# A change to a kernel

A Trainium2 kernel in Tile. Each change is traced through the code before it is run; then its result is given, and at the end why.

## The inputs

From the reference program:

~~~python
D_MODEL = 1024
BATCH = 1
SEQ = 1024
DEPTH = 1
N_META = 16
CHUNK = 64
META_PAD = (-N_META) % CHUNK
GLA_H = 4
GLA_DK = D_MODEL // 2 // GLA_H
GLA_DV = D_MODEL // GLA_H
GLA_LR = 16
GLA_TAU = 16.0
ML_H = 4
ML_DK = D_MODEL // 2 // ML_H
ML_DV = D_MODEL // ML_H
ML_CONV = 4
ML_F_BIAS = 3.0
D_FF = ((8 * D_MODEL // 3) + 127) // 128 * 128
FFN_CONV = 3
EPS = 1e-6
GLA_QK = GLA_H * GLA_DK
GLA_V = GLA_H * GLA_DV
ML_QK = ML_H * ML_DK
ML_V = ML_H * ML_DV
IN_SIZES = (GLA_QK, GLA_QK, GLA_V, GLA_V, GLA_LR,
            ML_QK, ML_QK, ML_V, ML_V, ML_H, ML_H,
            D_MODEL, D_MODEL)
N_IN = sum(IN_SIZES)
kernel_name = 'hybrid_gla_mlstm_convffn_meta'
_drawn_inputs = setup_inputs
def setup_inputs(seed: int = 0) -> dict:
    key = jax.random.key(seed)
    ks = jax.random.split(key, 24)
    nrm = lambda k, shape, s: jax.random.normal(k, shape, jnp.float32) * s
    f_off = sum(IN_SIZES[:10])
    b_in = nrm(ks[4], (DEPTH, N_IN), 0.02)
    b_in = b_in.at[:, f_off:f_off + ML_H].add(ML_F_BIAS)
    return {
        'x': jax.random.normal(ks[0], (BATCH, SEQ, D_MODEL), jnp.float32),
        'meta': nrm(ks[1], (N_META, D_MODEL), 1.0),
        'norm_mix': 1.0 + nrm(ks[2], (DEPTH, D_MODEL), 0.02),
        'w_in': nrm(ks[3], (DEPTH, D_MODEL, N_IN), D_MODEL ** -0.5),
        'b_in': b_in,
        'gla_w_gate': nrm(ks[5], (DEPTH, GLA_LR, GLA_QK), GLA_LR ** -0.5),
        'gla_b_gate': nrm(ks[6], (DEPTH, GLA_QK), 0.02),
        'gla_norm': 1.0 + nrm(ks[7], (DEPTH, GLA_DV), 0.02),
        'ml_conv_w': nrm(ks[8], (DEPTH, ML_CONV, 2 * ML_QK), ML_CONV ** -0.5),
        'ml_conv_b': nrm(ks[9], (DEPTH, 2 * ML_QK), 0.02),
        'ml_norm': 1.0 + nrm(ks[10], (DEPTH, ML_V), 0.02),
        'w_branch_gla': nrm(ks[11], (DEPTH, GLA_V, D_MODEL), GLA_V ** -0.5),
        'w_branch_ml': nrm(ks[12], (DEPTH, ML_V, D_MODEL), ML_V ** -0.5),
        'w_out': nrm(ks[13], (DEPTH, D_MODEL, D_MODEL), D_MODEL ** -0.5),
        'norm_ffn': 1.0 + nrm(ks[14], (DEPTH, D_MODEL), 0.02),
        'ffn_w_up': nrm(ks[15], (DEPTH, D_MODEL, 2 * D_FF), D_MODEL ** -0.5),
        'ffn_conv_w': nrm(ks[16], (DEPTH, FFN_CONV, 2 * D_FF), FFN_CONV ** -0.5),
        'ffn_conv_b': nrm(ks[17], (DEPTH, 2 * D_FF), 0.02),
        'ffn_w_down': nrm(ks[18], (DEPTH, D_FF, D_MODEL), D_FF ** -0.5),
        'norm_final': 1.0 + nrm(ks[19], (D_MODEL,), 0.02),
    }
def setup_inputs(seed=0):
    import zlib
    import numpy as np
    out = dict(_drawn_inputs(seed))
    spreads = {}
    factors = {'norm_mix': 3.16,
     'gla_b_gate': 8.0,
     'gla_norm': 8.0,
     'ml_conv_b': 64.0,
     'ml_norm': 64.0,
     'norm_ffn': 11.501,
     'ffn_conv_b': 11.531,
     'norm_final': 8.065}
    for name, (base, spread) in spreads.items():
        noise = np.random.default_rng([zlib.crc32(name.encode()), seed]).standard_normal(out[name].shape)
        drawn = base * np.exp(spread * noise) if base else spread * noise
        out[name] = __import__('jax').numpy.asarray(drawn.astype(out[name].dtype))
    for name, factor in factors.items():
        out[name] = (out[name] * factor).astype(out[name].dtype)
    return out
~~~

## The kernel

This version passes the check below. Parts that the changes do not touch are left out, as marked.

~~~python
from contextlib import ExitStack, nullcontext
from itertools import chain, islice
import concourse.bass as bass
import concourse.tile as tile
from concourse import mybir
from concourse._compat import with_exitstack
from concourse.masks import make_identity
F32 = mybir.dt.float32
F32R = mybir.dt.float32r
U8 = mybir.dt.uint8
AF = mybir.ActivationFunctionType
OP = mybir.AluOpType
PSUM = bass.MemoryType.PSUM
DRAM = bass.MemoryType.DRAM
P = 128
D = 1024
NM = 16
SEQ = 1024
T = NM + SEQ
NK = D // P
NP = SEQ + 2
T0 = NM - 2
NC = SEQ // P
H = 4
# ... lines 25 to 38 left out
def hybrid_kernel(ctx, tc, x, meta, norm_mix, w_in, b_in, gla_w_gate, gla_b_gate, gla_norm,
# ... lines 40 to 48 left out
    def hp(n):
        return tc.high_priority(offset=max(1, min(n, tc.cur_priority - floor[0])))
# ... lines 51 to 53 left out
    wp = wctx.enter_context(tc.tile_pool(name="wp", bufs=3))
# ... lines 55 to 105 left out
    PRI_W, PRI_E, PRI_Q, PRI_D, PRI_N, PRI_RAW = 2500, 2500, 600, 600, 400, 100
# ... lines 107 to 146 left out
    def proj_v(us, bB, slot, lo, done=lambda c, pt: None, groups=tuple((c,) for c in range(NC + 1))):
# ... lines 148 to 151 left out
        at = [(us[k // ks], k % ks) for k in range(NK)]
# ... lines 153 to 155 left out
        def product(c, k):
            t0 = NM + P * (c - 1)
            wH, wL = U.got[at[k][0]]
            x_ = ((xH, wH), (xH, wL), (xL, wH)) if c else ((xM, wH), (xM, wL))
            cols = slice(t0, t0 + P) if c else slice(48 * k, 48 * k + P)
            for i, (a, w) in enumerate(x_):
                nc.tensor.matmul(pts[c][:, :n], a[:, k, cols] if c else a[:, cols], w[:, at[k][1], :],
                                 start=(k == 0 and i == 0), stop=(k == NK - 1 and i == len(x_) - 1))
# ... lines 164 to 204 left out
    def v_units(s):
# ... lines 206 to 209 left out
        for k0, nk in ((0, 3), (3, 3), (6, 2)):
            parts = [(slice(0, DV), wsrc(w_in, k0, nk, O_GV, DV))]
            parts += [(slice(DV + p0, DV + p0 + n), wsrc(w_in, k0, nk, off, n)) for p0, off, n in SMALL]
            uv[0].append(U.add(parts, [P, nk, DV + NS], f"gv0_{k0}"))
# ... lines 214 to 234 left out
    def rows(dst, ap, off, n):
        small.append((dst, bass.AP(tensor=ap.tensor, offset=ap.offset + off, ap=[[P, n], [1, P]])))
# ... lines 237 to 239 left out
    at, nrow = [], 0
    for ap, off, n in segs:
        rows(va[nrow:nrow + n, :], ap, off, n)
        at.append(nrow)
# ... lines 244 to 247 left out
    for p0, off, n in SMALL:
        small.append((bsm[p0:p0 + n], bass.AP(tensor=b_in.tensor, offset=b_in.offset + off, ap=[[1, n], [1, 1]])))
# ... lines 250 to 273 left out
    def norm_x(i):
# ... lines 275 to 278 left out
        junk = xs.tile([P, D], F32, name=f"xj{i}", tag="of", bufs=1)
        nc.scalar.activation(junk[:n, :D], xt[:n, :D], AF.Square, accum_out=ss[:n])
        with hp(40):
# ... lines 282 to 287 left out
        for g in range(2):
# ... lines 289 to 293 left out
            for j in range(4):
                k = 4 * g + j
                turned.append(nc.tensor.transpose(tp[:, j, :n], xt[:n, k * P:(k + 1) * P], ident[:n, :n]))
# ... lines 297 to 304 left out
    def idle(n, w=256):
        with tc.issue_after(turned[-1].ins) if turned else nullcontext():
# ... lines 307 to 312 left out
    for g in range(2):
        turned.append(nc.tensor.matmul(gmix[:, 512 * g:512 * (g + 1)], ones, grow[:, 512 * g:512 * (g + 1)], start=True, stop=True))
# ... lines 315 to 370 left out
    rsc = dram.tile([2, H, T], F32, name="rsc")
# ... lines 372 to 403 left out
    def v_early():
        t = wp.tile([P, T], F32, name="v0a", tag="gst", bufs=1)[:, :4 * DV].rearrange("p (i n) -> p i n", n=DV)
        u = gp.tile([P, 2, NA], F32, name="v0b", tag="SA").rearrange("p a b -> p (a b)")[:, :4 * DV]
# ... lines 407 to 425 left out
        def done(c, pt):
            z = zs[c] = gp.tile([P, NS], F32, name=f"z{c}", tag="z", bufs=6)
            with hp(PRI_E):
# ... lines 429 to 459 left out
        at = lrs[4:8].rearrange("h (a b) -> h a b", b=w)
# ... lines 461 to 475 left out
    def load_r(s):
        heads[s]["r"] = []
        for j in range(2):
            r = hd.tile([P, T], F32, name=f"r{s}_{j}", tag="r", bufs=2)[:, :NP]
            nc.sync.dma_start(r, rdr[2 * s + j])
            heads[s]["r"].append(r)
# ... lines 482 to 492 left out
    def small_rows():
# ... lines 494 to 514 left out
        mp = chunks(m[:, NM - 1:NM - 1 + SEQ])[:, :, 0:1].to_broadcast([4, NC, P])
# ... lines 516 to 546 left out
    def post(s, o, om, sc, ncols):
# ... lines 548 to 552 left out
        if s < 3:
            ahead[s + 1].append(level(s + 1, 2))
# ... lines 555 to 558 left out
        for j in range(2):
# ... lines 560 to 575 left out
            oH = hd.tile([P, T], F32R, name=f"oH{s}_{j}", tag=("of", "oH")[j], bufs=1)[:, :NP]
            nc.scalar.activation(oH, r, AF.Copy)
            nc.vector.tensor_tensor(r, r, oH.bitcast(F32), OP.subtract)
            nc.sync.dma_start(osc[g, "H"][2 * h + j], oH.bitcast(F32))
            nc.sync.dma_start(osc[g, "L"][2 * h + j], r)
# ... lines 581 to 585 left out
    def decay(s):
        la = wtile(f"la{s}")
        pre = []
        for t0, n in TH_ALL:
            pt = ps.tile([P, 512], F32, name=f"pre{s}_{t0}", tag="s", bufs=3)
            decays["pre"] = nc.tensor.matmul(pt[:, :n], wg[:, P * s:P * (s + 1)], raw_s[:3 * NM, t0:t0 + n], start=True, stop=True)
            pre.append((pt[:, :n], slice(t0, t0 + n)))
# ... lines 593 to 596 left out
        if s == 0:
            with tc.issue_after(last.ins):
                last = nc.scalar.add_instruction(mybir.InstLoadActFuncSet(act_func_set_id=EXP_LN, name=nc.get_next_instruction_name()))
        with tc.issue_after(last.ins):
# ... lines 601 to 605 left out
    def level(s, b, between=None):
# ... lines 607 to 612 left out
        n = SEQ // (2 * b)
# ... lines 614 to 627 left out
        else:
# ... lines 629 to 633 left out
            nc.scalar.activation(pk[:, :SEQ], pk[:, :SEQ], AF.Exp, scale=1.0 / 16)
            for e, k, _ in early:
                nc.gpsimd.tensor_tensor(e, e, k, OP.mult)
        with tc.issue_after(between().ins) if between else nullcontext():
# ... lines 638 to 641 left out
    def gla(s):
# ... lines 643 to 647 left out
        Ac = [An[:, c // 2, :] if c % 2 else A[:, c, :] for c in range(NC)]
        def scores_diagonal():
            for g in range(2):
# ... lines 651 to 654 left out
                mark = nc.vector.copy_predicated(An if g else A.rearrange("p (i c) t -> p i c t", c=2)[:, :, 0, :],
                                                 lmask[0][:, None, :].to_broadcast([P, 4, P]), pt)
            return mark
        def turn():
            pt = ps.tile([P, 4, P], F32, name=f"sct{s}", tag="s", bufs=3)
            nc.tensor.matmul(pt, flip, A.rearrange("p (i c) t -> p i c t", c=2)[:, :, 1, :], start=True, stop=True)
# ... lines 661 to 666 left out
        def scores_large(pk, b):
            m = 64 // b
            pt = products(pk, b)
            for c in range(2):
                A2 = An if c else A.rearrange("p (i c) t -> p i c t", c=2)[:, :, 0, :]
# ... lines 672 to 675 left out
        def scores_small(pk, b):
            pt = products(pk, b)
            dst = A.rearrange("p (i c) (n h w) -> p i (c n) h w", c=2, h=2, w=b)[:, :, :, 1, :]
# ... lines 679 to 684 left out
        pks = ahead.pop(s, [])
        for b in LEVELS[len(pks):]:
            pks.append(level(s, b, (lambda: scores_small(pks.pop(0), b // 4)) if b > 2 else None))
            yield 2.3
        rows = small_rows() if s == 3 else iter(())
# ... lines 690 to 693 left out
        scores_large(pks.pop(0), 32)
        def rows_step(mark):
            with tc.issue_after(mark.ins), tc.issue_after(diagonal.ins):
                next(rows, None)
        rows_step(mark)
        yield 1.0
        pk = pks.pop(0)
        kh = wtile(f"kh{s}")
        bl = chunks(bcv)[:, :, P - 1:P]
        be = hd.tile([P, NC + 1], F32, name=f"be{s}", tag="be", bufs=2)
# ... lines 704 to 709 left out
        with tc.issue_after(small[0].ins):
# ... lines 711 to 723 left out
        nc.scalar.activation(qh[:, :SEQ], bcv, AF.Exp, scale=1.0 / 16)
        with tc.issue_after(diagonal.ins):
            nc.vector.tensor_tensor(qh[:, :SEQ], qh[:, :SEQ], qv, OP.mult)
        KT = hd.tile([P, T], F32, name=f"KT{s}", tag="of", bufs=1)
# ... lines 728 to 771 left out
        for c2 in range(NC // 2):
# ... lines 773 to 775 left out
            for i in range(2):
                c = 2 * c2 + i
                st.append(S)
                if c < NC - 1:
                    Sn = state(f"S{s}_{c}")
                    with hp(PRI_E):
# ... lines 782 to 804 left out
        for w in post(s, o, om[:, :DV], sc, [cc(C_GN + j) for j in range(2)]):
            yield w
            next(rows, None)
        for _ in rows:
            yield 0.5
    def mlstm(s):
# ... lines 811 to 815 left out
        nc.sync.dma_start(MB[:, :SEQ], rowb(rsc, h * T + NM, SEQ))
        WB = wtile(f"WB{s}")
        nc.sync.dma_start(WB[:, :SEQ], rowb(rsc, (H + h) * T + NM, SEQ))
# ... lines 819 to 824 left out
        kc = conv(hh["k"], 4 + h, "A", f"kc{s}")
# ... lines 826 to 828 left out
        with tc.issue_after(decays["rows"].ins):
# ... lines 830 to 837 left out
        nc.scalar.activation(wt[:, :SEQ], wt[:, :SEQ], AF.Exp, scale=-1.0)
        gp = hd.tile([P, NC], F32, name=f"gp{s}", tag="dl", bufs=2)
        nc.vector.tensor_copy(gp, chunks(WB[:, :SEQ])[:, :, P - 1])
        yield
        KT = hd.tile([P, T], F32, name=f"KT{s}", tag="of", bufs=1)
# ... lines 843 to 865 left out
        nc.vector.scalar_tensor_tensor(WB[:, :SEQ], qv, QS, WB[:, :SEQ], OP.mult, OP.mult)
# ... lines 867 to 920 left out
    for _ in kq_proj(0):
# ... lines 922 to 925 left out
    gp = gp_ctx.enter_context(tc.tile_pool(name="gp", bufs=1, side="right", reuse_waits="tile"))
    for tag, n in (("oA", 2), ("oB", 1), ("SA", 1), ("SB", 1), ("A22", 1)):
# ... lines 928 to 930 left out
    for p in range(2):
        n = (W0, W1)[p]
        for kk in range(2):
# ... lines 934 to 937 left out
            ra, rc, t12 = temp("ra", "oA", 2), temp("rc", "oB"), temp("t12", "SB")
            t34 = temp("t34", "A22")
# ... lines 940 to 942 left out
            nc.vector.tensor_tensor(t12[:, 0], rc[:, 0], ra[:, 0], OP.subtract)
            nc.vector.tensor_tensor(t34[:, 0], rc[:, 1], rc[:, 0], OP.subtract)
            nc.vector.tensor_tensor(t12[:, 1], rc[:, 1], t12[:, 0], OP.subtract)
            nc.vector.tensor_tensor(t34[:, 1], ra[:, 1], t12[:, 1], OP.subtract)
            for r0, t in ((0, t12), (8, t34)):
# ... lines 948 to 950 left out
    for _ in v_early():
# ... lines 952 to 954 left out
        for _ in merge_gate(j):
# ... lines 956 to 958 left out
    psG = psG_ctx.enter_context(tc.tile_pool(name="psG", bufs=1, space=PSUM, reuse_waits="tile"))
    for b in ("Y0", "Z0", "X1", "Y1", "Z1", "V0", "V1", "X0"):
# ... lines 961 to 965 left out
    def block_weights(q):
        off = GP[q][0]
        rg = wp.tile([P, NK, P], F32, name=f"gg{q}", tag="wr", bufs=2)
        nc.sync.dma_start(rg, wsrc(w_in, 0, NK, off, P))
        ru = wp.tile([P, NK, P], F32, name=f"gu{q}", tag="wr", bufs=2)
# ... lines 971 to 977 left out
        a["A11"], a["A12"] = two(rg, "A1")
        yield
        sa = gp.tile([P, NK, P], F32, name=f"gSA{q}", tag="SA")
        nc.vector.tensor_tensor(sa[:, 0:4], ru[:, 0:4], ru[:, 4:8], OP.add)
        nc.vector.tensor_tensor(sa[:, 4:8], rg[:, 0:4], ru[:, 0:4], OP.subtract)
        a["S1"], a["S3"] = two(sa, "SA")
        yield
        sb = gp.tile([P, NK, P], F32, name=f"gSB{q}", tag="SB")
        nc.vector.tensor_tensor(sb[:, 0:4], sa[:, 0:4], rg[:, 0:4], OP.subtract)
# ... lines 987 to 989 left out
        t = gp.tile([P, NK, P], F32R, name=f"gA22_{q}", tag="A22")
        a["A22"] = t[:, 0:4], t[:, 4:8]
# ... lines 992 to 996 left out
    X_ROWS = {"B11": (0, T0), "B21": (4, T0), "B22": (4, T0 + 512)}
    T_ROWS = {"T1": 0, "T2": 4, "T3": 8, "T4": 12}
    def gate_product(out, q, p, aname, bname, start, stop):
        aH, aL = GA[q][aname]
        n = (W0, W1)[p]
        for k in range(4):
# ... lines 1003 to 1007 left out
            for j, (a, b) in enumerate(((aH, bh), (aH, bl), (aL, bh))):
                nc.tensor.matmul(out[:, :n], a[:, k, :], b, start=start and k == 0 and j == 0,
                                 stop=stop and k == 3 and j == 2, skip_group_check=True)
    gout, first = {}, []
    def gate_piece(q, p):
        n, at = (W0, W1)[p], W0 * p
        V, X, Y, Z = (psG.tile([P, 512], F32, name=f"g{b}{q}_{p}", tag=f"{b}{p}") for b in "VXYZ")
# ... lines 1015 to 1020 left out
        e1, e2 = (oB[:, i, 256 * p:256 * p + 256] for i in range(2))
        h2 = slice(n - 256, n)
        gate_product(V, q, p, "A12", "B21", True, True)
        gate_product(X, q, p, "A11", "B11", True, True)
        with hp(PRI_E):
            nc.scalar.activation(g1, V[:, :n], AF.Copy)
            first.append(nc.vector.tensor_tensor(g1, X[:, :n], g1, OP.add))
        yield
        gate_product(Y, q, p, "S1", "T1", True, True)
        gate_product(Z, q, p, "S3", "T3", True, True)
        yield
        gate_product(X, q, p, "S2", "T2", False, True)
        with hp(PRI_E):
            nc.scalar.activation(u2, X[:, :n], AF.Copy)
            nc.vector.tensor_tensor(e2, Y[:, h2], u2[:, h2], OP.add)
            nc.vector.tensor_tensor(e2, Z[:, h2], e2, OP.add)
        yield
        gate_product(Y, q, p, "S4", "B22", False, True)
        gate_product(Z, q, p, "A22", "T4", False, True)
        with hp(PRI_E):
            nc.vector.tensor_tensor(e1, Y[:, h2], u2[:, h2], OP.add)
            nc.vector.tensor_tensor(g2, Z[:, :n], u2, OP.add)
        func, c = GP[q][3:]
        for i, e, g in ((1, e2, g2), (0, e1, g1)):
# ... lines 1045 to 1047 left out
    def gate_store(q):
        _, dst, i = GP[q][:3]
        oA, oB = gout.pop(q)
# ... lines 1051 to 1056 left out
    def weights_step(q):
        if q < len(GP):
            with hp(PRI_W if q == 0 else 1), tc.issue_after(first[0].ins) if q == 1 else nullcontext():
                next(gw[q])
# ... lines 1061 to 1063 left out
    V_PRODUCTS = {1: {"X": ("B11", "A11"), "V": ("B21", "A12"), "Y": ("T1", "S1"), "Z": ("T3", "S3")},
                  2: {"X": ("T2", "S2"), "Y": ("B22", "S4"), "Z": ("T4", "A22")}}
    V_OPS, V_BIAS, V_OUT, V_U2, V_RAW = {}, {}, {}, {}, {}
    def v_fetch(i):
# ... lines 1068 to 1073 left out
        raw = wp.tile([P, 2, 2 * DV], F32, name=f"vr{i}", tag="wr", bufs=2)
        nc.sync.dma_start(raw, w_in[:, off:off + 2 * DV].rearrange("(h k p) n -> p h k n", h=2, p=P)[:, :, k])
        a11, a12, a21, a22 = raw[:, 0, :DV], raw[:, 1, :DV], raw[:, 0, DV:], raw[:, 1, DV:]
        t = gp.tile([P, 2, DV], F32, name=f"vs{i}", tag="SA")
        h, l = (wp.tile([P, 4, DV], F32R, name=f"v{x}{i}", tag="w" + x) for x in "HL")
        def split(j, src):
            n = src.shape[1]
            nc.scalar.activation(h[:, j:j + n], src, AF.Copy)
            nc.vector.tensor_tensor(l[:, j:j + n], src, h[:, j:j + n].bitcast(F32), OP.subtract)
        nc.vector.tensor_tensor(t[:, 0], a21, a22, OP.add)
        if ph == 1:
            nc.vector.tensor_tensor(t[:, 1], a11, a21, OP.subtract)
            split(0, raw[:, :, :DV])
            names = ("A11", "A12", "S1", "S3")
            split(2, t)
            V_OPS[i] = {x: (h[:, j], l[:, j]) for j, x in enumerate(names)}
        else:
            nc.vector.tensor_tensor(t[:, 0], t[:, 0], a11, OP.subtract)
            nc.vector.tensor_tensor(t[:, 1], a12, t[:, 0], OP.subtract)
            split(0, t)
            split(2, raw[:, :, DV:])
            V_OPS[i] = {x: (h[:, j], l[:, j]) for j, x in enumerate(("S2", "S4", "A21", "A22"))}
            V_RAW[i] = raw[:, :, :DV]
    def v_product(i, t, b):
# ... lines 1098 to 1108 left out
        for j, (a, w) in enumerate(((xh, wh), (xh, wl), (xl, wh))):
            opens = ph == 1 and k == 0 and j == 0
            with tc.issue_after(V_OPEN[b, t % 2].ins) if opens and t > 1 else nullcontext():
                mm = nc.tensor.matmul(out, a, w, start=opens and t < 2, stop=k == 3 and j == 2, skip_group_check=True)
            if opens and t < 2:
                V_OPEN[b, t % 2] = mm
    V_BANKS, V_OPEN = {}, {}
    def v_meta(i):
# ... lines 1117 to 1120 left out
        with hp(1):
            nc.scalar.activation(m[:, 0:2], V_RAW[i], AF.Copy)
            nc.vector.tensor_tensor(m[:, 2:4], V_RAW[i], m[:, 0:2].bitcast(F32), OP.subtract)
        for h in range(2):
            c0 = 48 * (4 * h + k)
            for a, ws in enumerate(((m[:, h], m[:, 2 + h]), V_OPS[i][("A21", "A22")[h]])):
                for j, w in enumerate(ws):
                    opens = k == 0 and h == 0 and j == 0
                    with tc.issue_after(V_OPEN["m"].ins) if opens and a else nullcontext():
                        mm = nc.tensor.matmul(V_BANKS["m"][:, DV * a:DV * (a + 1)], xM[:, c0:c0 + P], w,
                                              start=opens and a == 0, stop=k == 3 and h == 1 and j == 1,
                                              skip_group_check=True)
                    if opens and a == 0:
                        V_OPEN["m"] = mm
    def v_bank(b, t):
        return V_BANKS[b, t % 2][:, DV * (t // 2):DV * (t // 2 + 1)]
    def v_first(s, t):
        tag, bufs = (("oA", 2), ("oA", 2), ("oB", 1), ("A22", 1))[t]
        o = V_OUT[s, t] = gp.tile([P, 2, 2, DV], F32, name=f"vo{s}_{t}", tag=tag, bufs=bufs)
        bias = V_BIAS[s][:, :DV]
        with hp(PRI_E):
            nc.vector.tensor_tensor(o[:, 0, 0], v_bank("X", t), bias, OP.add)
            nc.scalar.activation(o[:, 1, 1], v_bank("Y", t), AF.Copy)
            nc.vector.tensor_tensor(o[:, 0, 0], v_bank("V", t), o[:, 0, 0], OP.add)
            nc.vector.tensor_tensor(o[:, 1, 1], v_bank("Z", t), o[:, 1, 1], OP.add)
    def v_second(s, t):
        o = V_OUT[s, t]
        with hp(PRI_E):
            u = V_U2[s]
            nc.vector.tensor_tensor(u, v_bank("X", t).unsqueeze(1).to_broadcast([P, 2, DV]),
                                    V_BIAS[s].rearrange("p (a n) -> p a n", a=2), OP.add)
            nc.vector.tensor_tensor(o[:, 0, 1], v_bank("Y", t), u[:, 0], OP.add)
            nc.vector.tensor_tensor(o[:, 1, 0], v_bank("Z", t), u[:, 1], OP.add)
# ... lines 1154 to 1156 left out
    def v_meta_out(s):
        pt = V_BANKS["m"]
        lo = gp.tile([NM, 2 * DV], F32, name=f"vlo{s}", tag="SA")
        with hp(PRI_E):
# ... lines 1161 to 1165 left out
    for _ in range(4):
        weights_step(0)
    behind = None
    for q in range(len(GP)):
        for p in range(2):
            g = gate_piece(q, p)
            next(g)
            if p == 1:
                weights_step(q + 1)
            next(g)
            if p == 1:
                weights_step(q + 1)
            if behind:
                next(behind)
# ... lines 1180 to 1183 left out
            if q == 0 and p == 1:
                with tc.issue_after(last.ins):
                    masks(gp)
            next(g)
            behind = g
    next(behind)
    gate_store(len(GP) - 1)
    i = 0
    while i < len(V_STEPS):
# ... lines 1193 to 1197 left out
        with hp(1):
# ... lines 1199 to 1212 left out
        with hp(1):
# ... lines 1214 to 1224 left out
    hd = heads_ctx.enter_context(tc.tile_pool(name="hd", bufs=1, side="right", reuse_waits="tile"))
    ps = heads_ctx.enter_context(tc.tile_pool(name="ps", bufs=1, space=PSUM, reuse_waits="tile"))
    for tag, w, n in (("oH", T, 1), ("of", T, 1), ("k1", T + 3, 1), ("junk", DV, 1), ("om", DV + 1, 1), ("raw", T, 1),
                      ("r", T, 2), ("S", DV + 1, 4), ("w", T, 5)):
        for i in range(n):
            t = hd.tile([P, w], F32R if tag == "raw" else F32, name=f"{tag}_{i}", tag=tag, bufs=n)
            if tag == "raw":
                raw_s, raw_f = t, t.bitcast(F32)
                with hp(PRI_RAW):
# ... lines 1234 to 1243 left out
    A = hd.tile([P, NC, P], F32, name="A", tag="A", bufs=1)
    nc.gpsimd.memset(A, 0.0)
    tcol = hd.tile([P, NC + 1, 4, 4], F32, name="tcol")
    side, credit, gap = [], 0.0, 5.0
    def advance():
        nonlocal gap
        while side:
            s, n, gen = side[0]
            try:
                next(gen)
# ... lines 1254 to 1256 left out
            except StopIteration:
                side.pop(0)
# ... lines 1259 to 1271 left out
    def load_og():
        t = {"H": xH, "L": xL}
# ... lines 1274 to 1277 left out
    def branch_gla(j):
# ... lines 1279 to 1285 left out
        for k, i in order:
# ... lines 1287 to 1290 left out
            if k == NK - 1:
                with hp(PRI_E):
# ... lines 1293 to 1298 left out
    for s in range(8):
        if s == 0:
            decay(0)
        side.append([s, 0, (gla if s < 4 else mlstm)(s)])
        if s == 0:
            kq1 = kq_proj(1)
            with tc.issue_after(decays["pre"].ins):
                w1 = next(kq1)
# ... lines 1307 to 1339 left out
    r2 = r2_ctx.enter_context(tc.tile_pool(name="r2", bufs=1, side="right", reuse_waits="tile"))
# ... lines 1341 to 1346 left out
    def prod3(u, X, kouter, name, between=None):
# ... lines 1348 to 1352 left out
        XH, XL = X
# ... lines 1354 to 1365 left out
    yg = [r2.tile([P, T], F32, name=f"yg{j}", tag=f"Y{j}")[:, :NP] for j in range(NK)]
# ... lines 1367 to 1369 left out
    for p in "HL":
        t = [r2.tile([P, 2, 4 * W0], F32R, name=f"om{p}{i}", tag=f"O{p}{i}") for i in range(3)]
        om_[p] = [t[k // 2][:, k % 2, :NP] for k in range(6)]
        om_[p] += [r2.tile([P, T], F32R, name=f"om{p}3{x}", tag=f"O{p}3{x}")[:, :NP] for x in "ab"]
        for i in range(3):
            U.after = nc.sync.dma_start(t[i][:, :, :NP].bitcast(F32), osc["m", p][2 * i:2 * i + 2].rearrange("k p n -> p k n")).ins
    for k in (6, 7):
        for p in "HL":
            U.after = nc.sync.dma_start(om_[p][k].bitcast(F32), osc["m", p][k]).ins
    U.close = ubm[2:3]
    om_ = om_["H"], om_["L"]
    for j in range(n_bg):
        U.after = nc.sync.dma_start(yg[j], ysc[j]).ins
    second_gates = {}
    def load_gate(j):
        if j % 2:
            t = r2.tile([P, T], F32, name=f"sb{j}", tag="hn", bufs=1)[:, :NP]
# ... lines 1387 to 1389 left out
        with hp(100):
            U.after = nc.sync.dma_start(t, gsc["b"][j]).ins
# ... lines 1392 to 1395 left out
    for j in range(n_bg, NK):
        pt = prod3(ubg[j], og, False, "bg")
        with hp(PRI_E):
            nc.vector.tensor_tensor(th(yg[j]), pt, th(yg[j]), OP.mult)
    r1_ctx.close()
    ry = mix_ctx.enter_context(tc.tile_pool(name="ry", bufs=1, reuse_waits="tile"))
# ... lines 1402 to 1407 left out
    yM = r2.tile([P, 512], F32R, name="yM", tag="yM")[:, :NK * 34 + 94]
# ... lines 1409 to 1432 left out
    sums = iter(range(KH))
    def by_piece(t, i):
        return t[:, 2:NP].rearrange("p (h q w) -> p h q w", h=2, q=2)[:, :, i, :]
    for j in range(NK):
        sb = second_gates.pop(j)
        def merge(i, pt):
            with hp(PRI_E):
# ... lines 1440 to 1446 left out
        with hp(PRI_E):
            h2 = m3[:, j, 0:2]
            nc.scalar.activation(h2, sb[:, 0:2], AF.Copy)
            nc.vector.tensor_tensor(m3[:, j, 32:34], sb[:, 0:2], h2.bitcast(F32), OP.subtract)
            for _ in range((0, 2, 1, 1, 0, 0, 0, 0)[j]):
                k = next(sums)
                raw, t = (ry.tile([P, 2048], F32, name=f"ws{p}{k}", tag=f"R{p}{(3, 1)[k % 2]}") for p in "HL")
                hl = [ry.tile([P, 4, 512], F32R, name=f"wsp{p}", tag=f"R{p}1") for p in "HL"] if k < KS else None
                with hp(1), tc.issue_after(U.after):
                    down_sums(k, raw.rearrange("p (h n) -> p h n", h=2), t.rearrange("p (q n) -> p q n", q=4), hl)
        with hp(PRI_E if j == NK - 1 else 1):
            for i in range(2):
                z, yh, yl = by_piece(sb, i), y_rows("H", i, j), y_rows("L", i, j)
# ... lines 1460 to 1466 left out
    for t in range(NC + 1):
        a = r2.tile([P, T], F32, name=f"h{t}", tag=f"Y{t - 1}") if t else r2.tile([P, T], F32, name="h0", tag="OH3b")
# ... lines 1469 to 1472 left out
        hacc.append(a)
# ... lines 1474 to 1480 left out
    Br, Bt = {}, {}
    def pieces(i):
        for p in "HL":
            if i:
                r = [ry.tile([P, 8, W1], F32R, name=f"B{p}{b}", tag=f"R{p}{b}") for b in range(4)]
                spare[p] = r[3][:, 4:, :].rearrange("p a (b n) -> p (a b) n", n=P)
            else:
                r = [r2.tile([P, n, W0], F32R, name=f"C{p}{b}", tag=f"O{p}{b}")
                     for b, n in (("0", 8), ("1", 8), ("2", 8), ("3a", 4))]
            Bt[p, i], Br[p, i] = r[:2], r[2:]
# ... lines 1491 to 1497 stand in the diff
            nc.sync.dma_start(hsc[t - 1], hacc[t][:, :D])
        v = const.tile([P, 1], F32, name=f"hv{t}", tag="hv", bufs=2)
        nc.scalar.activation(hss[:, t, :], hss[:, t, :], AF.Identity, bias=epsb, accum_out=v)
        rs = const.tile([P, 1], F32, name=f"hr{t}", tag="hr", bufs=2)
        nc.gpsimd.tensor_tensor(rs, v, mhalf, OP.pow)
        hn = r2.tile([P, T], F32, name=f"hn{t}", tag="hn", bufs=1)[:, :D]
        if t in FULL:
            nc.vector.scalar_tensor_tensor(hn[:n], hacc[t][:n, :D], rs[:n], gffn[:n], OP.mult, OP.mult)
        else:
            nc.scalar.activation(hn[:n], hacc[t][:n, :D], AF.Copy, scale=rs[:n])
        return hn
    def norm2b(t, hn):
        n = 2 if t == 0 else P
        if t:
            hT[t] = r2.tile([P, NK, 130], F32, name=f"hT{t}", tag=f"Y{t - 1}")
            if t == 5:
                nc.vector.memset(hT[5][:, :, 0:2], 0.0)
        for g in range(2):
            tp = psF.tile([P, 4, P], F32, name=f"htp{t}_{g}", tag=("Y1", "Z1")[g])
            for j in range(4):
                k = 4 * g + j
                nc.tensor.transpose(tp[:, j, :n], hn[:n, k * P:(k + 1) * P], ident[:n, :n])
            dst = hT[t][:, 4 * g:4 * g + 4, 2:130] if t else halo[:, 4 * g:4 * g + 4, :]
            if t in FULL:
                nc.scalar.activation(dst, tp[:, :, :n], AF.Copy)
            else:
                for j in range(4):
# ... lines 1525 to 1559 stand in the diff
            eng.tensor_tensor(l, src, h.bitcast(F32), OP.subtract)
        def two(src, name):
            nonlocal nth
            nth += 1
            if nth % 4 == 0:
                h, l = spare["H"], spare["L"]
            else:
                h, l = (wp.tile([P, NK, P], F32R, name=f"{p}{name}_{q}", tag="w" + p) for p in "HL")
            split(src, h, l)
            return [(h[:, 4 * i:4 * i + 4], l[:, 4 * i:4 * i + 4]) for i in range(2)]
        a = PAIRS[q] = {}
        a["A11"], a["A12"] = two(rg, "A1")
        yield
        nc.vector.tensor_tensor(sa[:, 0:4], ru[:, 0:4], ru[:, 4:8], OP.add)
        nc.vector.tensor_tensor(sa[:, 4:8], rg[:, 0:4], ru[:, 0:4], OP.subtract)
        a["S1"], a["S3"] = two(sa, "SA")
        yield
        late.tensor_tensor(sb[:, 0:4], sa[:, 0:4], rg[:, 0:4], OP.subtract)
        late.tensor_tensor(sb[:, 4:8], rg[:, 4:8], sb[:, 0:4], OP.subtract)
        a["S2"], a["S4"] = two(sb, "SB")
        yield
        raw = spare["raw"]
        nc.sync.dma_start(raw, wsrc(w_up, 4, 4, FF + P * q, P))
        t = r2.tile([P, NK, P], F32R, name=f"A22_{q}", tag="Y1") if q < NJ - 1 else \
            wp.tile([P, NK, P], F32R, name=f"A22_{q}", tag="wH")
# ... lines 1585 to 1591 stand in the diff
        src, r0 = BLOCK[bname]
        n = (W0, W1)[p]
# ... lines 1594 to 1606 stand in the diff
        u2 = u2[:, p, :n]
# ... lines 1608 to 1615 stand in the diff
        yield
        product(Y, q, p, "S1", "T1", True, True)
        product(Z, q, p, "S3", "T3", True, True)
        yield
        product(X, q, p, "S2", "T2", False, True)
# ... lines 1621 to 1630 stand in the diff
        yield
    def gate_pair(q):
        cv = []
        if q >= KH:
            old = r2.tile([P, 2, 512], F32, name=f"old{q}", tag="hn", bufs=1)
            for i, slot in enumerate((2, 4)):
                (nc.gpsimd if q == NJ - 1 else nc.sync).dma_start(old[:, i].rearrange("p (r c) -> p r c", r=2), ad[q - KH][:, :, slot])
        for i, (u, tag) in enumerate(zip(us[q], ("Y6", "Y3"))):
            jj = q + NJ * i
            y = r2.tile([P, T], F32, name=f"cv{q}_{i}", tag=tag)[:, :SEQ]
            nc.scalar.activation(y, u[:, 2:NP], AF.Identity, bias=fc[:, 3, jj:jj + 1], scale=fc[:, 2, jj:jj + 1])
            for j in (1, 0):
                nc.vector.scalar_tensor_tensor(y, u[:, j:SEQ + j], fc[:, j, jj:jj + 1], y, OP.mult, OP.add)
            cv.append(y)
# ... lines 1645 to 1647 left out
        t = r2.tile([P, SEQ], F32, name=f"a{q}", tag="Y7")
        nc.vector.tensor_tensor(t, g, u_, OP.mult)
        a1, a2 = t[:, :512], t[:, 512:]
        if q < KH:
            s3 = r2.tile([P, 512], F32, name=f"s3_{q}", tag="hn", bufs=1)
# ... lines 1653 to 1656 left out
        else:
# ... lines 1658 to 1661 left out
            s4 = r2.tile([P, 512], F32, name=f"s4_{q}", tag="yM")
# ... lines 1663 to 1666 left out
    hn = []
    def spare_row():
        t = wp.tile([P, T], F32, name="u2raw", tag="gst", bufs=1)
        spare["u2"] = t[:, :2 * W0].rearrange("p (a b) -> p a b", b=W0)
        spare["raw"] = t[:, 2 * W0:2 * W0 + 512].rearrange("p (k n) -> p k n", n=P)
    def second_norm():
        u, a = hn.pop(0)
        norm2b(u, a)
# ... lines 1675 to 1681 stand in the diff
        for k in ks:
            wH, wL = U.got[us_[k // n_k]]
            if t:
                yh, yl = (y_rows(p, pc, k)[:, hf, t0:t0 + P] for p in "HL")
                terms = ((yh, wH), (yh, wL), (yl, wH))
            else:
                yk = yM[:, 34 * k:34 * k + P]
# ... lines 1689 to 1692 left out
    def out_sum(pt, t, n, w):
        m, wide = 2 if t == 0 else P, DV * w
        with hp(PRI_E):
            h = hacc[t][:m, DV * n:DV * n + wide]
            nc.vector.tensor_tensor(h, pt[:m, :wide], h, OP.add)
            if t == 0:
                lo = r2.tile([P, T], F32, name=f"hlo{n}", tag="OL3b")[:2, :wide]
                nc.scalar.activation(lo, pt[32:34, :wide], AF.Copy)
                nc.vector.tensor_tensor(h, h, lo, OP.add)
            if t in FIVE:
                junk = r2.tile([P, T], F32, name=f"hj{n}_{t}", tag="OL3b")[:, :wide]
# ... lines 1704 to 1710 left out
    PO = ("X1", "V0", "X0", "Y0", "Z0", "V1")
    for tag in ("X1", "V0", "X0", "Y1", "Z1", "V1", "Y0", "Z0"):
        psF.tile([P, 512], F32, name=f"b{tag}", tag=tag)
    def normed():
        for t in (1, 0, 5, 2, 6):
            with hp(PRI_N):
                hn.append((t, norm2a(t)))
# ... lines 1718 to 1722 left out
    npo, later = 0, iter(())
# ... lines 1724 to 1726 left out
    for i, m, group in plan:
# ... lines 1728 to 1738 left out
        for t in group:
            pts.append(po_bank(m, t, PO[npo % 6]))
            npo += 1
        for ks in cuts:
            for _ in range(1 if i == 0 and ks[0] % 2 == 0 and 4 * m + ks[0] // 2 < 7 else 0):
                k = next(sums)
                raw, t = (r2.tile([P, 2048], F32, name=f"ws{p}{k}", tag=f"O{p}{k % 3}") for p in "HL")
                with tc.issue_after(last.ins):
                    down_sums(k, raw.rearrange("p (h n) -> p h n", h=2), t.rearrange("p (q n) -> p q n", q=4))
            U.get(us_[ks[0] // n_k])
            for t, pt in zip(group, pts):
                out_product(pt, t, us_, ks, w)
                if ks[-1] == NK - 1:
                    out_sum(pt, t, n, w)
                next(later, None)
        if i and m > 1:
# ... lines 1755 to 1761 stand in the diff
        if q < NJ:
            next(preps[q])
    with hp(PRI_W):
        for _ in range(3):
            prep_step(0)
    spare_row()
    prep_step(0)
    behind = None
    for q in range(NJ):
        for p in range(2):
            g = piece(q, 1 - p if q == NJ - 1 else p)
            if q == 0 and p == 0:
                next(g)
                second_norm()
# ... lines 1776 to 1781 stand in the diff
                continue
            next(g)
            for half in range(2):
                if p == 1:
                    with tc.issue_after(parts[-1].ins) if q == 0 else nullcontext():
                        prep_step(q + 1)
                if half == 0:
                    next(g)
            if behind:
                next(behind)
# ... lines 1792 to 1796 left out
            next(g)
            behind = g
            if q == NJ - 1 and p == 0:
                next(behind)
                behind = None
                gate_pair(q - 1)
    next(behind)
    splits_a = []
    steps = [(r, ph, k) for r in range(2) for ph in (1, 2) for k in range(KH)]
    PRODUCTS = {1: {"X": ("A11", "B11"), "Y": ("S1", "T1"), "Z": ("S3", "T3"), "V": ("A12", "B21")},
                2: {"X": ("S2", "T2"), "Y": ("S4", "B22"), "Z": ("A22", "T4")}}
    ring, slots = {}, [0]
# ... lines 1809 to 1812 left out
    def split_w(raw, n):
# ... lines 1814 to 1817 left out
        splits.append(nc.vector.tensor_tensor(l, raw, h.bitcast(F32), OP.subtract))
# ... lines 1819 to 1821 left out
    def fetch(i, tile):
# ... lines 1823 to 1827 left out
        if i < KS:
            nc.sync.dma_start(a, ad[k][:, r, 0:4])
            n, names = 4, ("S1", "A12", "S3", "A11")
            for j, ws in enumerate((("B11", "B21"), ("T1", "T3"))):
# ... lines 1832 to 1837 left out
        elif ph == 1:
# ... lines 1839 to 1841 left out
            n, names = 4, ("S1", "A12", "S3", "A11")
            o["B11"], o["B21"] = split_w(wa, 2)
        else:
# ... lines 1845 to 1848 left out
            n, names = 3, ("S2", "A22", "S4")
        h = r2.tile([P, 4, 256], F32R, name=f"aH{i}", tag="Y1") if i == 0 else wp.tile([P, 4, 256], F32R, name=f"aH{i}", tag="wH")
# ... lines 1851 to 1853 left out
        splits_a.append(nc.vector.tensor_tensor(l, a[:, :n], h.bitcast(F32), OP.subtract).ins)
# ... lines 1855 to 1860 left out
        else:
            o["T2"], o["T4"] = split_w(wb, 2)
# ... lines 1863 to 1868 left out
    def down(i, p, b):
        r, ph, k = steps[i]
        an, wn = PRODUCTS[ph][b]
        (aH, aL), (wH, wL) = ops[i][an], ops[i][wn]
        c = slice(P * p, P * p + P)
        for j, (x_, w_) in enumerate(((aH, wH), (aH, wL), (aL, wH))):
            nc.tensor.matmul(banks[b, p], x_[:, c], w_, start=ph == 1 and k == 0 and j == 0,
                             stop=k == KH - 1 and j == 2, skip_group_check=True)
    FIRST = 6
# ... lines 1878 to 1884 stand in the diff
                r2.tile([P, T], F32, name=f"first{i}", tag=tag)[:, :D]
        for i in range(3):
            fetch(i, first_tile)
    open_round(0)
    for group in ((0, 1), (2,), (3,), (4,), (5,)):
        for p in (1, 0) if 0 in group else (0, 1):
            for i in group:
                for b in PRODUCTS[1]:
                    down(i, p, b)
        with hp(PRI_D):
            for i in [i + 3 for i in group if i + 3 < FIRST]:
                fetch(i, first_tile)
        if 0 in group:
            with tc.issue_after(splits[GATE_AT].ins):
# ... lines 1899 to 1907 left out
    def open_acc(t):
        acc[t] = dp.tile([P, D], F32, name=f"acc{t}", tag="acc", bufs=8)
        with hp(PRI_D):
            nc.sync.dma_start(acc[t], hsc[t])
    def add(t, n, src):
        h = acc[t][:, 512 * n:512 * n + 512]
        with hp(200):
# ... lines 1915 to 1929 left out
    def finish(t, rs=None):
# ... lines 1931 to 1934 left out
        done.append(t)
# ... lines 1936 to 1947 left out
    def first_half(r, p):
        t = 2 * r + p
        add(t, 0, banks["X", p])
        add(t + 4, 1, banks["Y", p])
        add(t + 4, 1, banks["Z", p])
        add(t, 0, banks["V", p])
    def u2_of(r, p):
        u2 = dp.tile([P, 512], F32, name=f"u2_{r}{p}", tag="u2", bufs=2)
        with hp(200):
            nc.scalar.activation(u2, banks["X", p], AF.Copy)
# ... lines 1958 to 1960 left out
    def ahead(i):
        nonlocal fetched
        while fetched < min(i + 1 + AHEAD, len(steps)):
            j = fetched
            with hp(PRI_D):
# ... lines 1966 to 1968 left out
    while i < len(steps):
# ... lines 1970 to 1978 left out
        if r == 0 and ph == 2 and k == 0:
            with hp(PRI_D):
# ... lines 1981 to 1991 left out
        for p in range(2):
            t = 2 * r + p
            if last and p:
                for b in PRODUCTS[ph]:
                    for j in range(tail):
                        down(i + j, p, b)
                    if b == "X":
# ... lines 1999 to 2003 left out
                        with tc.issue_after(sq71.ins):
                            scale_weighed(t - 1, 0, rs2, nc.sync)
                    elif b == "Y":
# ... lines 2007 to 2009 left out
                        with tc.issue_after(y_sum.ins):
                            weighed = weigh(t + 4, 1)
                    else:
                        with tc.issue_after(weighed.ins):
                            z_sum = add(t + 4, 0, banks[b, p])
                        with tc.issue_after(mean_of[t].ins):
                            half_square(t + 4, 0)
                        rs7 = rstd_final(t + 4)
                        with tc.issue_after(z_sum.ins):
                            finish_half(t + 3, 0, rs6)
                            prior = finish_half(t + 3, 1, rs6)
                        with tc.issue_after(prior.ins):
                            prior = finish_half(t, 1, rs3)
                        with tc.issue_after(mean_of[t + 4].ins):
                            scale_weighed(t, 0, rs3, nc.sync)
                            scale_weighed(t + 4, 1, rs7, nc.scalar)
                        with tc.issue_after(prior.ins):
# ... lines 2027 to 2034 left out
            else:
                u2 = u2_of(r, p)
                add(t, 1, banks["Y", p])
                add(t + 4, 0, banks["Z", p])
                for tt, n in ((t, 1), (t + 4, 1), (t + 4, 0)):
                    summed = add(tt, n, u2)
                if last:
                    with tc.issue_after(splits_a[-1]):
# ... lines 2043 to 2045 left out
                    with tc.issue_after(summed.ins):
# ... lines 2047 to 2062 left out
_OUTS = [((1, SEQ, D), "float32")]
def kernel(**inputs):
# ... lines 2065 to 2071 left out
    for name in _INS:
        a = _np.ascontiguousarray(inputs[name])
        arrays[f"in_{name}_dram"] = a
        args.append(nc.dram_tensor(f"in_{name}_dram", a.shape, _mybir.dt.from_np(a.dtype), kind="ExternalInput").ap())
    for i, (shape, dtype) in enumerate(_OUTS):
        dt = _mybir.dt.from_np(_np.dtype(dtype))
        args.append(nc.dram_tensor(f"out_{i}_dram", shape, dt, kind="ExternalOutput").ap())
# ... lines 2079 to 2082 left out
~~~

## The check

Each version is built for the chip and then run in the instruction-level simulator with its race detector on. The run must end, and the outputs must be finite and agree with the reference within bounds. A version can fail by a data race, a semaphore race, a deadlock, NaN or inf, wrong values, a read of memory that it has not written, or a refusal by the build. The simulator fills memory that was never written with NaN and refuses most reads of bytes that still belong to an earlier tile. Tile gives a tile its slot at its first write; tiles of one tag take their slots in the order in which the code first writes them, while other ready work may be reordered; a deadlock over slots is found when the kernel is built.

## Change 1, to the kernel above

~~~diff
--- before.py
+++ after.py
@@ -1491,7 +1491,7 @@
     halo = const.tile([P, NK, 2], F32, name="halo")
     hT = {}
     parts = []
-    FULL = (8,)
+    FULL = (7, 8)
     def norm2a(t):
         n = 2 if t == 0 else P
         if t:
@@ -1525,35 +1525,46 @@
                     nc.scalar.activation(dst[:, j], tp[:, j, :n], AF.Copy, scale=cc(C_GF + 4 * g + j))
         if t == 0:
             nc.vector.tensor_copy(hT[1][:, :, 0:2], halo)
+    halves = []
     def combos(i):
         p, c0 = i // 2, 128 * (i % 2) + (2 if i == 1 else 0)
         o, w = (0, 130) if i == 0 else (2, 128)
         A, B = hT[1 + i][:, :, o:130], hT[5 + i][:, :, o:130]
-        t12, t34 = (r2.tile([P, 8, 130], F32, name=f"T{g}_{i}", tag=f"O{p_}3b")[:, :, :w]
-                    for g, p_ in ((12, "H"), (34, "L")))
+        def whole():
+            return [r2.tile([P, 8, 130], F32, name=f"T{g}_{i}", tag=f"O{p_}3b")[:, :, :w] for g, p_ in ((12, "H"), (34, "L"))]
         def split(dst, r0, src):
             h, l = (dst[q, p][r0 // 8][:, r0 % 8:r0 % 8 + src.shape[1], c0:c0 + w] for q in "HL")
             nc.scalar.activation(h, src, AF.Copy)
             parts.append(nc.vector.tensor_tensor(l, src, h.bitcast(F32), OP.subtract))
+        if i == 3:
+            t = r2.tile([P, T], F32, name=f"Ta_{i}", tag="hn", bufs=1)[:, :SEQ].rearrange("p (a k t) -> p a k t", a=2, k=4)
+            a12, a34 = t[:, 0], t[:, 1]
+        else:
+            t12, t34 = whole()
+            a12, a34 = t12[:, 0:4], t34[:, 0:4]
         split(Br, 0, A)
-        nc.vector.tensor_tensor(t12[:, 0:4], B[:, 0:4], A[:, 0:4], OP.subtract)
-        split(Bt, 0, t12[:, 0:4])
-        nc.vector.tensor_tensor(t34[:, 0:4], B[:, 4:8], B[:, 0:4], OP.subtract)
-        split(Bt, 8, t34[:, 0:4])
-        nc.vector.tensor_tensor(t12[:, 4:8], B[:, 4:8], t12[:, 0:4], OP.subtract)
+        nc.vector.tensor_tensor(a12, B[:, 0:4], A[:, 0:4], OP.subtract)
+        split(Bt, 0, a12)
+        nc.vector.tensor_tensor(a34, B[:, 4:8], B[:, 0:4], OP.subtract)
+        split(Bt, 8, a34)
+        yield
+        if i == 3:
+            t12, t34 = whole()
+        nc.vector.tensor_tensor(t12[:, 4:8], B[:, 4:8], a12, OP.subtract)
         split(Bt, 4, t12[:, 4:8])
         split(Br, 8, B[:, 4:8])
         nc.vector.tensor_tensor(t34[:, 4:8], A[:, 4:8], t12[:, 4:8], OP.subtract)
         split(Bt, 12, t34[:, 4:8])
+        yield
     nth = 0
     PAIRS = {}
     def prep_pair(q):
-        late = nc.gpsimd if q > 1 else nc.vector
+        late = nc.gpsimd if q > 2 else nc.vector
         rg = wp.tile([P, NK, P], F32, name=f"rg{q}", tag="wr", bufs=2)
         nc.sync.dma_start(rg, wsrc(w_up, 0, NK, P * q, P))
         ru = wp.tile([P, NK, P], F32, name=f"ru{q}", tag="wr", bufs=2)
         nc.sync.dma_start(ru, wsrc(w_up, 0, NK, FF + P * q, P))
-        sa = r2.tile([P, NK, P], F32, name=f"SA{q}", tag="Y0")
+        sa = r2.tile([P, NK, P], F32, name=f"SA{q}", tag="Y2" if q else "Y0")
         sb = r2.tile([P, NK, P], F32, name=f"SB{q}", tag="Y4")
         def split(src, h, l, eng=nc.vector):
             nc.scalar.activation(h, src, AF.Copy)
@@ -1585,7 +1596,7 @@
         a["A22"] = t[:, 0:4], t[:, 4:8]
         split(raw, *a["A22"], late)
         yield
-    us = {}
+    us, evens, ends = {}, [], []
     BLOCK = {"B11": (Br, 0), "B21": (Br, 4), "B22": (Br, 8), "T1": (Bt, 0), "T2": (Bt, 4), "T3": (Bt, 8), "T4": (Bt, 12)}
     def product(out, q, p, aname, bname, start, stop):
         aH, aL = PAIRS[q][aname]
@@ -1594,13 +1605,14 @@
         for k in range(4):
             bh, bl = (src[x_, p][(r0 + k) // 8][:, (r0 + k) % 8, :] for x_ in "HL")
             for j, (a, b) in enumerate(((aH, bh), (aH, bl), (aL, bh))):
-                nc.tensor.matmul(out[:, :n], a[:, k, :], b, start=start and k == 0 and j == 0,
-                                 stop=stop and k == 3 and j == 2, skip_group_check=True)
+                mm = nc.tensor.matmul(out[:, :n], a[:, k, :], b, start=start and k == 0 and j == 0,
+                                      stop=stop and k == 3 and j == 2, skip_group_check=True)
+        return mm
     def piece(q, p):
         n = (W0, W1)[p]
         V, X, Y, Z = (psF.tile([P, 512], F32, name=f"{b}{q}_{p}", tag=f"{b}{p}") for b in "VXYZ")
         if q not in us:
-            us[q] = [r2.tile([P, T], F32, name=f"ug{q}", tag="Y5"), r2.tile([P, T], F32, name=f"uu{q}", tag="Y2")] \
+            us[q] = [r2.tile([P, T], F32, name=f"ug{q}", tag="Y5"), r2.tile([P, T], F32, name=f"uu{q}", tag="Y0")] \
                 if q % 2 == 0 else [r2.tile([P, T], F32, name=f"u{i}{q}", tag=f"O{p_}3b") for i, p_ in enumerate("HL")]
             us[q].append(spare["u2"])
         ug, uu, u2 = us[q]
@@ -1608,8 +1620,9 @@
         g1, g2 = (u[:, W0 * p:W0 * p + n] for u in (ug, uu))
         e1, e2 = (u[:, 514 + 256 * p:770 + 256 * p] for u in (ug, uu))
         h2 = slice(n - 256, n)
-        product(V, q, p, "A12", "B21", True, True)
-        product(X, q, p, "A11", "B11", True, True)
+        with tc.issue_after(ends[0].ins) if (q, p) == (0, 1) else nullcontext():
+            product(V, q, p, "A12", "B21", True, True)
+            product(X, q, p, "A11", "B11", True, True)
         with hp(PRI_E):
             nc.scalar.activation(g1, V[:, :n], AF.Copy)
             nc.vector.tensor_tensor(g1, X[:, :n], g1, OP.add)
@@ -1621,10 +1634,10 @@
         with hp(PRI_E):
             nc.scalar.activation(u2, X[:, :n], AF.Copy)
             nc.vector.tensor_tensor(e2, Y[:, h2], u2[:, h2], OP.add)
-            nc.vector.tensor_tensor(e2, Z[:, h2], e2, OP.add)
+            evens.append(nc.vector.tensor_tensor(e2, Z[:, h2], e2, OP.add))
         yield
         product(Y, q, p, "S4", "B22", False, True)
-        product(Z, q, p, "A22", "T4", False, True)
+        ends.append(product(Z, q, p, "A22", "T4", False, True))
         with hp(PRI_E):
             nc.vector.tensor_tensor(e1, Y[:, h2], u2[:, h2], OP.add)
             nc.vector.tensor_tensor(g2, Z[:, :n], u2, OP.add)
@@ -1675,7 +1688,10 @@
         if u in (5, 7):
             pieces((u - 5) // 2)
         if u > 4:
-            combos(u - 5)
+            halves.append(combos(u - 5))
+            next(halves[-1])
+            if u < 7:
+                next(halves.pop())
     def out_product(pt, t, us_, ks, w):
         n_k, wide = 4 // w, DV * w
         pc, hf, t0 = (t - 1) % 4 // 2, (t - 1) // 4, 128 * ((t - 1) % 2)
@@ -1755,7 +1771,7 @@
             if m == 2 and group[0] in FOUR[2:]:
                 second_norm()
             if m == 3 or group[0] in FOUR[:2]:
-                with hp(PRI_N):
+                with hp(PRI_E):
                     hn.append((group[0], norm2a(group[0])))
     preps = [prep_pair(q) for q in range(NJ)]
     def prep_step(q):
@@ -1776,6 +1792,9 @@
                 next(g)
                 next(g)
                 second_norm()
+                with tc.issue_after(evens[-1].ins):
+                    next(halves[0])
+                next(halves[1])
                 next(g)
                 with tc.issue_after(parts[-1].ins):
                     prep_step(1)
@@ -1878,7 +1897,7 @@
     GATE_AT = 3
     with hp(PRI_D):
         open_ring()
-        places = iter(("Y0", "Y4", "wr", "wr", "Y5", "Y0", "Y2", "Y4", "wr", "wr", "Y5", "Y0", "Y2", "Y4", "wr", "wr"))
+        places = iter(("Y2", "Y4", "wr", "wr", "Y5", "Y2", "Y0", "Y4", "wr", "wr", "Y5", "Y2", "Y0", "Y4", "wr", "wr"))
         def first_tile():
             tag = next(places)
             return wp.tile([P, D], F32, name=f"first{i}", tag=tag, bufs=2) if tag == "wr" else \
~~~

### Trace

1. The diff, hunk by hunk.
 - `FULL = (7, 8)`: row block 7 takes the vector scaling by `gffn` in `norm2a` and the whole-group copy in `norm2b`.
 - `combos` becomes a generator with two yields. For `i == 3` the early temporaries move to tag `hn`, and `whole()` allocates `OH3b`/`OL3b`.
 - `late` is the vector engine up to q = 2. `SA{q}` goes to `Y2` for q > 0, and `Y0` for q = 0.
 - `uu{q}` for even q goes from `Y2` to `Y0`. `product` returns its last matmul. `evens` and `ends` collect instructions.
 - V and X of piece (0,1) are issued after `ends[0]`.
 - `second_norm` drives `halves`. FOUR's `norm2a` priority changes from `PRI_N` to `PRI_E`.
 - The branch at (0,0) runs the two outstanding halves. `places` swaps `Y0` with `Y2`.

2. `FULL`. Does block 7 get the norm weight exactly once? `scalar_tensor_tensor(hn[:n], hacc[t][:n, :D], rs[:n], gffn[:n], OP.mult, OP.mult)` applies it on n = 128 rows. `norm2b` then uses the plain `activation(dst, tp[:, :, :n], AF.Copy)` instead of the `cc(C_GF + ...)` scaling. `dst` is `[P, 4, 128]` and so is the source. The weight comes in once. The PSUM source and SBUF output are legal for the scalar engine. Where `gffn` is filled is left out; Tile tracks that write as a tensor dependency if it comes earlier in the code.

3. Generator calls. For u = 5, `halves` gets combos(0), one `next` runs the first half, and `next(halves.pop())` runs the second up to the final yield. No StopIteration arises. u = 6 does the same. For u = 7 and u = 8 only the first half runs, leaving `halves = [combos(2), combos(3)]`, provided 7 precedes 8. `pieces` at u = 7 needs this order too. FOUR's definition is left out. The two `second_norm` calls under `m == 2 and group[0] in FOUR[2:]` would pop FOUR's first two, and the (0,0) branch pops the other two. With the order 3, 7, 4, 8, combos(2) has `hT[3]` and `hT[7]`, and combos(3) has `hT[4]` and `hT[8]`.

4. The (0,0) branch. Is `evens[-1]` there? The first `next(g)` does V and X, then `second_norm()`; the second does Y and Z; the third does X with S2 and appends to `evens`. Then `second_norm()` and `with tc.issue_after(evens[-1].ins): next(halves[0])` follow. The list has one entry, a vector instruction. The fourth `next(g)` appends `ends[0]`, before piece (0,1) exists. Both names are bound on time.

5. Can `evens[-1]` depend on what is ordered behind it? It reads Z0 (S3 with T3 at p = 0), Y0 and u2. The p = 0 blocks come from combos(0) and combos(1), which both completed in code. It writes `uu0`. No path leads to combos(2)'s second half, so there is no cycle. `ends[0]` needs A22/T4 at p = 0, on bank Z0. Piece (0,1) uses V1 and X1, so this edge also closes no cycle.

6. Values in `combos`. For i = 2, `a12, a34` are the low halves of `t12, t34`, and the second half computes `B[:, 4:8] - a12`, the same expression as before. For i = 3, `[:, :SEQ]` of a 1040-wide tile is 1024 = 2·4·128, and w = 128 matches since `o, w = (2, 128)`. `split` reads `src.shape[1]` = 4. The second half writes `t12[:, 4:8]` and `t34[:, 4:8]` before it reads them; the unwritten low halves of `T12_3`/`T34_3` are never read. T4 is `A - T2` as before.

7. Tag `hn`, one slot. Order: hn4, hn8, `Ta_3`, then `s3_0` in gate_pair(0). hn8's write waits for hn4's transposes, which come later in the code but depend on nothing of hn8. `Ta_3` waits for the transposes of hn8, emitted just before it in `norm2b(8)`. Its last reader is combos(3)'s second half, ahead of gate_pair(0). None of these waits loops.

8. Tags `Y2` and `Y0`. combos(2)'s second half still reads `hT[3]` in Y2 after `piece(0,0)` has begun. Under the old tag `uu0` would wait for Y2 while its own writer `evens[-1]` is ordered before that reader; that would be a cycle. The new line puts `uu0` in Y0. Y0's occupants up to `uu0` are `yg0`, hacc1, hT1, SA0, uu0. SA0's readers are in the first three steps of prep 0, run before any piece. SA1, first written in the second step of prep 1, takes Y2 after hT3's last read. `hT[7]` sits in Y6 and `hT[8]` in Y7. Their next tenants are `cv` and `a0` from gate_pair(0), which come later. `ug0` in Y5 follows hT6, finished by combos(1).

9. Steady state. SA{q} for q ≥ 1 and even uu{q} simply exchange slots: uu2 follows uu0, read by gate_pair(0), and SA3 follows SA2. The tail list has Y0 and Y2 exchanged throughout, so each first tile follows the same kind of tenant. Other uses of these two tags in left-out lines are not visible.

10. Tags `OH3b` and `OL3b`. `T12_2` and `T34_2` now live from second_norm(7) until after `evens[-1]`. Does anything else take the tag in between? `hlo{n}` is for t = 0, and `hj{n}_{t}` is under `if t in FIVE`. The products left after that pop belong to FOUR, so by the printed lines neither runs. A FOUR alternative could stand in left-out lines 1704 to 1710; that is not visible. If it used OL3b, an out_sum could wait on a slot freed only behind piece (0,0), a slot deadlock. Afterwards `T12_3`/`T34_3` wait for combos(2)'s second half, emitted one line earlier. Then `u0_1`/`u1_1` follow at q = 1.

11. Blocks at p = 1. All T2, T4 and B22 writes for combos(2) and (3) are emitted before piece (0,1), so its matmuls have tracked dependencies. `parts[-1]` at `prep_step(1)` is the last vector split of combos(3), which depends on nothing in prep 1.

12. PSUM. Transposes of blocks 4 and 8 use Y1 and Z1; piece (0,0) uses V0, X0, Y0 and Z0. X0 keeps its bits from A11/B11 to S2/T2 and no other group enters that bank. Y0 and Z0 likewise keep their bits until the flag-less continuation. Piece (0,1) first writes Y1 and Z1 after the block 8 transposes are evacuated, by slot order.

13. Engines and priority. For q = 2 `late` is vector, with both inputs in SBUF, fp32 arithmetic over all partitions from 0. `PRI_E` alters only priority; `hv` and `hr` have two slots, and each is released by a `norm2a` step that waits only on earlier rows.

14. Weighing. The riskiest new access is the late read of `hT[3]` and `hT[7]`, closed by `tag="Y0"` for `uu{q}` and `"Y2" if q else "Y0"` for SA. The remaining doubt is a slot deadlock through a left-out tenant of OL3b, Y0 or Y2. The forecast is a pass.

Verdict before the run: it passes the check (chance of passing: 84 in 100).

### Result

The version passed the check. It also gave the right result on a Trainium2 chip.

## Why change 1 passed

A near version deadlocked:

~~~text
DeadlockException: Deadlock detected!
Tile ringH0_17657 (needed by I-17667, InstDMACopy from kernel.py::1854) is waiting for a slot of tag 'RH0' of pool 'ry' (bufs=1); all of that tag's slots are held by BH0_12339.
Tile rg2_12801 (needed by I-12802, InstDMACopy from kernel.py::1564) is waiting for a slot of tag 'wr' of pool 'wp' (bufs=2); all of that tag's slots are held by rg1_12610, ru1_12612.
Tile ringL0_17661 (needed by I-17668, InstDMACopy from kernel.py::1854) is waiting for a slot of tag 'RL0' of pool 'ry' (bufs=1); all of that tag's slots are held by BL0_12343.
[cut]
~~~

From that version to this one:

~~~diff
--- before.py
+++ after.py
@@ -1565,5 +1565,5 @@
         ru = wp.tile([P, NK, P], F32, name=f"ru{q}", tag="wr", bufs=2)
         nc.sync.dma_start(ru, wsrc(w_up, 0, NK, FF + P * q, P))
-        sa = r2.tile([P, NK, P], F32, name=f"SA{q}", tag="Y0")
+        sa = r2.tile([P, NK, P], F32, name=f"SA{q}", tag="Y2" if q else "Y0")
         sb = r2.tile([P, NK, P], F32, name=f"SB{q}", tag="Y4")
         def split(src, h, l, eng=nc.vector):
@@ -1613,5 +1613,5 @@
         V, X, Y, Z = (psF.tile([P, 512], F32, name=f"{b}{q}_{p}", tag=f"{b}{p}") for b in "VXYZ")
         if q not in us:
-            us[q] = [r2.tile([P, T], F32, name=f"ug{q}", tag="Y5"), r2.tile([P, T], F32, name=f"uu{q}", tag="Y2")] \
+            us[q] = [r2.tile([P, T], F32, name=f"ug{q}", tag="Y5"), r2.tile([P, T], F32, name=f"uu{q}", tag="Y0")] \
                 if q % 2 == 0 else [r2.tile([P, T], F32, name=f"u{i}{q}", tag=f"O{p_}3b") for i, p_ in enumerate("HL")]
             us[q].append(spare["u2"])
@@ -1898,5 +1898,5 @@
     with hp(PRI_D):
         open_ring()
-        places = iter(("Y0", "Y4", "wr", "wr", "Y5", "Y0", "Y2", "Y4", "wr", "wr", "Y5", "Y0", "Y2", "Y4", "wr", "wr"))
+        places = iter(("Y2", "Y4", "wr", "wr", "Y5", "Y2", "Y0", "Y4", "wr", "wr", "Y5", "Y2", "Y0", "Y4", "wr", "wr"))
         def first_tile():
             tag = next(places)
~~~

`combos(2)` reads `hT[3]`, which holds the one slot of `Y2`, and `hT[7]`, in `Y6`. Its second half is issued under `tc.issue_after(evens[-1].ins)`. `evens[-1]` writes `e2`, a slice of `uu0`, so `uu0` must already have a slot. In this version that slot is `Y0`: its last tenants before `uu0` are `hT1`, read out by `combos(0)`, then `SA0`, read out in the first three steps of prep 0. Neither waits for `evens[-1]`. `SA1`, the next tenant of `Y2`, comes after `hT[3]`'s last read.

The near version put `uu0` in `Y2`. Its first write needed `hT[3]` released, the release needed `combos(2)`'s second half, and that half was ordered behind the write: a cycle.

The printed message does not name this pair; it is cut. What it prints fits as likely consequences: `rg2_12801` waits for `wr`, held by `rg1_12610` and `ru1_12612`, because prep 1 cannot proceed; `ringH0_17657` and `ringL0_17661` wait for `BH0_12339` and `BL0_12343`, whose products never end. Hunks 1 and 2 exchange the tags, and hunk 3 exchanges them in the tail. Whether hunk 1 or 3 alone is needed was not run. The rule comes from the code and the check's text: a tile needs its slot at its first write, and `issue_after` adds an order that must not run against the release.

The trace in hindsight. The forecast was right. Step 8 decided it: it names the cycle under the old tag, and the near version deadlocked. Step 5 is false in one detail: `evens[-1]` "reads Z0 (S3 with T3 at p = 0), Y0 and u2". It reads `Z[:, h2]` and `e2`; the instruction before it reads `Y0` and `u2`. The conclusion holds through that dependency. Step 3's block order rested on the left-out definition of `FOUR`. Step 10 left a slot deadlock open over left-out lines, and step 9 left other uses of `Y0` and `Y2` open; the clean build settles that no slot deadlock arises there.

To carry over. When a change delays the readers of a single-slot tile behind a named instruction with `issue_after`, check which slot that instruction's own output needs. If it is the slot those readers still hold, the build deadlocks.
